# A change to a kernel

A Trainium2 kernel in Tile. Each change is traced through the code before it is run; then its result is given, and at the end why.

## The inputs

From the reference program:

~~~python
D_MODEL = 1024
BATCH = 1
SEQ = 1024
DEPTH = 1
DEC_BATCH = 1
DEC_SEQ = 32
PAST_LEN = 256
CHUNK = 64
GLA_H = 6
GLA_DK = 32
GLA_DV = 64
GLA_RANK = 16
GLA_GATE_NORM = 16.0
HG_H = 5
HG_DK = 64
HG_DV = 64
ML_H = 5
ML_DK = 64
ML_DV = 64
ML_CONV = 4
D_MIX = GLA_H * GLA_DV + HG_H * HG_DV + ML_H * ML_DV
D_FF = 2816
FFN_CONV = 3
EPS = 1e-6
NEG_BIG = -1e30
SPLIT_SIZES = (GLA_H * GLA_DK, GLA_H * GLA_DK, GLA_H * GLA_DV, GLA_RANK, GLA_H * GLA_DV,
               HG_H * HG_DK, HG_H * HG_DK, HG_H * HG_DV, HG_H * HG_DV,
               ML_H * ML_DK, ML_H * ML_DK, ML_H * ML_DV, ML_H, ML_H, ML_H * ML_DV)
N_IN = sum(SPLIT_SIZES)
kernel_name = 'hybrid_gla_hgrn2_mlstm_stream_step'
_drawn_inputs = setup_inputs
def setup_inputs(seed: int = 0) -> dict:
    key = jax.random.key(seed)
    ks = jax.random.split(key, 32)
    def nrm(k, shape, s):
        return s * jax.random.normal(k, shape, jnp.float32)
    def gain(k, shape):
        return 1.0 + 0.05 * jax.random.normal(k, shape, jnp.float32)
    D = D_MODEL
    return {
        'x_prompt': nrm(ks[0], (BATCH, SEQ, D), 1.0),
        'x_sample': nrm(ks[1], (DEC_BATCH, DEC_SEQ, D), 1.0),
        'state_gla': nrm(ks[2], (DEPTH, DEC_BATCH, GLA_H, GLA_DK, GLA_DV), 0.5),
        'state_hgrn': nrm(ks[3], (DEPTH, DEC_BATCH, HG_H, HG_DK, HG_DV), 1.0),
        'state_mlstm_C': nrm(ks[4], (DEPTH, DEC_BATCH, ML_H, ML_DK, ML_DV), 0.1),
        'state_mlstm_n': nrm(ks[5], (DEPTH, DEC_BATCH, ML_H, ML_DK), 0.1),
        'state_mlstm_m': nrm(ks[6], (DEPTH, DEC_BATCH, ML_H), 1.0),
        'cache_mlstm_conv': nrm(ks[7], (DEPTH, DEC_BATCH, ML_CONV - 1, 2 * ML_H * ML_DK), 1.0),
        'cache_ffn_conv': nrm(ks[8], (DEPTH, DEC_BATCH, FFN_CONV - 1, 2 * D_FF), 1.0),
        'g_mix_pre': gain(ks[9], (DEPTH, D)),
        'g_mix_post': gain(ks[10], (DEPTH, D)),
        'g_ffn_pre': gain(ks[11], (DEPTH, D)),
        'g_ffn_post': gain(ks[12], (DEPTH, D)),
        'w_in': nrm(ks[13], (DEPTH, D, N_IN), D ** -0.5),
        'gla_w_gate': nrm(ks[14], (DEPTH, GLA_RANK, GLA_H * GLA_DK), GLA_RANK ** -0.5),
        'gla_b_gate': nrm(ks[15], (DEPTH, GLA_H * GLA_DK), 0.1),
        'hgrn_lb': nrm(ks[16], (DEPTH, HG_H * HG_DK), 0.1),
        'ml_conv_w': nrm(ks[17], (DEPTH, ML_CONV, 2 * ML_H * ML_DK), ML_CONV ** -0.5),
        'ml_conv_b': nrm(ks[18], (DEPTH, 2 * ML_H * ML_DK), 0.01),
        'ml_b_i': nrm(ks[19], (DEPTH, ML_H), 0.1),
        'ml_b_f': jnp.linspace(3.0, 6.0, ML_H, dtype=jnp.float32)[None, :] + nrm(ks[20], (DEPTH, ML_H), 0.1),
        'g_head': gain(ks[21], (DEPTH, D_MIX)),
        'w_out': nrm(ks[22], (DEPTH, D_MIX, D), D_MIX ** -0.5),
        'ffn_w_up': nrm(ks[23], (DEPTH, D, 2 * D_FF), D ** -0.5),
        'ffn_conv_w': nrm(ks[24], (DEPTH, FFN_CONV, 2 * D_FF), FFN_CONV ** -0.5),
        'ffn_conv_b': nrm(ks[25], (DEPTH, 2 * D_FF), 0.01),
        'ffn_w_down': nrm(ks[26], (DEPTH, D_FF, D), D_FF ** -0.5),
    }
def setup_inputs(seed=0):
    import zlib
    import numpy as np
    out = dict(_drawn_inputs(seed))
    spreads = {}
    factors = {'ml_conv_b': 2.765, 'ffn_conv_b': 6.807}
    for name, (base, spread) in spreads.items():
        noise = np.random.default_rng([zlib.crc32(name.encode()), seed]).standard_normal(out[name].shape)
        drawn = base * np.exp(spread * noise) if base else spread * noise
        out[name] = __import__('jax').numpy.asarray(drawn.astype(out[name].dtype))
    for name, factor in factors.items():
        out[name] = (out[name] * factor).astype(out[name].dtype)
    return out
~~~

## The kernel

This version passes the check below. Parts that the changes do not touch are left out, as marked.

~~~python
import heapq
from contextlib import ExitStack
import numpy as np
import concourse.bass as bass
import concourse.tile as tile
from concourse import mybir
from concourse._compat import with_exitstack
F32 = mybir.dt.float32
F32R = mybir.dt.float32r
BF16 = mybir.dt.bfloat16
I32 = mybir.dt.int32
AF = mybir.ActivationFunctionType
ALU = mybir.AluOpType
PSUM = bass.MemoryType.PSUM
# ... lines 15 to 32 left out
PROD = dict(p1=("A11", "B11"), p2=("A12", "B21"), p3=("S4", "B22"), p4=("A22", "T4"), p5=("S1", "T1"),
# ... lines 34 to 44 left out
TC = dict(schedule_with_timeline_sim=True)
# ... lines 46 to 53 left out
def body(ctx: ExitStack, tc: tile.TileContext, a: dict):
# ... lines 55 to 62 left out
    def split(hi, lo, src, eng=None, heng=None):
        if heng is None:
# ... lines 65 to 67 left out
        (eng or pool).tensor_tensor(lo, src, hi.bitcast(F32), op=ALU.subtract)
# ... lines 69 to 108 left out
    def const(name, shape, dt=F32, src=None):
        t = cp.tile(shape, dt, name=name)
        if src is not None:
# ... lines 112 to 191 left out
    HSET = (2, 0, 4, 5)
# ... lines 193 to 221 left out
    def scale_x(g):
        for (u, off, n) in units_of(g):
            x = x_in.pop(u, None)
            x = load_x(u) if x is None else x
# ... lines 226 to 248 left out
    def weights(src, pool_, name, shape, tags=("wr", "wh", "wl"), bufs=(3, 4), eng=None, raw=None, heng=None,
                low=None, kept=False):
        r = raw
        if r is None:
# ... lines 253 to 256 left out
        if kept:
            sp.dma_start(l.bitcast(F32), low.bitcast(F32))
            if heng is None:
# ... lines 260 to 263 left out
        split(h, l, r, eng, heng)
        if low is not None:
            sp.dma_start(low.bitcast(F32), l.bitcast(F32))
        return h, l, r
    def out_units(g, dst, dst_s, rng, src, smp_off=None, rows=slice(0, 128), drows=None):
        t0, pl, sl = GROUPS[g]
        u0, nu = t0 // 128, pl // 128
        drows = rows if drows is None else drows
        sp.dma_start(dst[(slice(u0, u0 + nu), drows) + rng].rearrange("u p n -> p u n"),
                     src[rows, :pl].rearrange("p (u n) -> p u n", n=128))
        if sl:
            so = pl if smp_off is None else smp_off
            sp.dma_start(dst_s[(drows,) + rng], src[rows, so:so + sl])
    def inproj(g, xh, xl, normed, scaled=None):
# ... lines 278 to 282 left out
        def feat(t):
            wh, wl, _ = weights(a["w_feat"][t if t < 9 else t - 1], pa, f"wf{g}_{t}", [128, 8, 128],
                             eng=dve, heng=dve if t in HSET else None, raw=wraw.pop(t, None),
# ... lines 286 to 290 left out
        def conv(j, ps):
# ... lines 292 to 301 left out
            L = W - 3
# ... lines 303 to 310 left out
            ins = dve.scalar_tensor_tensor(o, th[:, :L], 1.0, y, op0=ALU.add, op1=ALU.mult)
# ... lines 312 to 316 left out
            return ins
        def vg_weights(blk):
# ... lines 319 to 321 left out
            for i, (src, ks, low) in enumerate(parts):
                wh, wl, _ = weights(src, pa, f"wt{g}_{blk}_{i}", [128, len(ks), 256 if blk else 282],
                                    raw=wraw.pop((blk, i), None), eng=dve, low=low, kept=g > 0)
# ... lines 325 to 410 left out
        def decays(f, ins):
# ... lines 412 to 426 left out
        def store_k(f, k, rows=slice(0, 128)):
            out_units(g, qkb_d, qkbs_d, (1, SLOT[f], slice(None)), k, None, rows)
# ... lines 429 to 436 left out
        def rows():
# ... lines 438 to 512 left out
        row = rows()
# ... lines 514 to 525 left out
        for t, f in ((4, 1), (5, 2)):
            ps = feat(t)
            q = t1("q", 2)
            ins = silu_q(q, ps, 0)
            store_q(f, q)
            decays(f - 1, ins)
# ... lines 532 to 535 left out
        ins = silu_q(q, ps1, 64)
        store_q(3, q)
        decays(2, ins)
        next(row, None)
        yield
        for t, j in ((10, 0), (11, 1), (12, 2), (13, 3)):
            ins = conv(j, feat(t))
            if j == 0:
                decays(3, ins)
# ... lines 545 to 565 left out
    def mixer(u, g, ci0):
# ... lines 567 to 685 left out
        def level(li, c, sc, lv):
# ... lines 687 to 693 left out
            if c > 1:
                L = Ld[li % 4][:, :, :n]
# ... lines 696 to 702 left out
            else:
                L = k4
# ... lines 705 to 961 left out
    def col_operands(pool_, q, s, between=lambda: None):
# ... lines 963 to 983 left out
        ins = halves("T4", t4)
# ... lines 985 to 1127 left out
    def down_all(ph, p6, gp):
# ... lines 1129 to 1163 left out
        count = [0]
        def raw(name):
            t, b = places[count[0] % 7]
            count[0] += 1
# ... lines 1168 to 1210 left out
        def rows(us):
            return slice(fcol(us[0]), fcol(us[0]) + 384)
        ASRC = dict(p1=lambda k: h_d[2 * k, :, rows(UPPER)], p2=lambda k: h_d[2 * k + 1, :, rows(UPPER)],
                    p4=lambda k: h_d[2 * k + 1, :, rows(LOWER)], p5=lambda k: s_d[k, :, 0], p6=lambda k: s_d[k, :, 3],
                    p7=lambda k: s_d[k, :, 1], p3=lambda k: s_d[k, :, 2])
        BSRC = dict(p1=lambda k: a["w_dn"][2 * k, :, :512], p2=lambda k: a["w_dn"][2 * k + 1, :, :512],
# ... lines 1217 to 1305 left out
        side.append(mixers(g))
    p1s.close()
    p2s = ExitStack()
    p2 = p2s.enter_context(tc.tile_pool(name="p2", bufs=1, side="right"))
    wo = [], [], out_weights(p2)
    p3s = ExitStack()
    x0 = p3s.enter_context(tc.tile_pool(name="p3", bufs=1, side="right")).tile([128, 8, 2, SUBS[0][1]], F32, name="xg0")
    xlate[0] = x0
    n0, n1 = SUBS[0][1], SUBS[1][1]
    smp = DEC // 2
    pool.memset(x0[:, :, 1, smp:smp + 2], 0.0)
    firsts = [outproj(p2, wo, u) for u in RING]
    merge(pipeline(firsts), 27, 3 * NMIX + 2)
    pump(1000)
    last = [outproj(p2, wo, u) for u in (6, 7)]
    for x in (last[0], last[0], last[1]):
        next(x)
    sp.dma_start(x0[:, :, 0, :], xn_d[:, :, 0:n0])
    sp.dma_start(x0[:, :, 1, :smp], xn_d[:, :, HW:HW + smp])
    sp.dma_start(x0[:, :, 1, smp + 2:smp + 130], xn_d[:, :, fcol(4):fcol(5)])
    pws.close()
    mxs.close()
    p4s, p5s, p6s, p7s, p8s, p9s = (ExitStack() for _ in range(6))
    p0 = p4s.enter_context(tc.tile_pool(name="p4r", bufs=1, side="left"))
    p4 = p4s.enter_context(tc.tile_pool(name="p4", bufs=1, side="left"))
    pxs = ExitStack()
    px = [pxs.enter_context(tc.tile_pool(name=f"px0{i}", bufs=1, side="left")) for i in range(2)]
    psf = p4s.enter_context(tc.tile_pool(name="psf", bufs=1, space=PSUM))
    praw += [p0, p4]
    upper.append(psf)
    raw0 = up_raw(0)
    pt = p5s.enter_context(tc.tile_pool(name="p5", bufs=1, side="left"))
    tail.append(lambda name: pt.tile([128, 1024], F32, tag="tail", name=name, bufs=3))
    jks.append(lambda name: pt.tile([128, 512], BF16, name=name))
    next(firsts[-1])
    next(last[0])
    next(last[1])
    ops = up_operands(0, raw0)
    W0 = next(ops)
    X = [col_operands(px, {f"B{k + 1}{j + 1}": x0[:, 4 * k:4 * k + 4, j, :] for k in range(2) for j in range(2)}, 0,
                      lambda: next(ops))]
    p3s.close()
    tp = p6s.enter_context(tc.tile_pool(name="p6", bufs=1, side="left"))
    x1 = tp.tile([128, 8, 2, n1], F32, name="xg1")
    xlate[1] = x1
    sp.dma_start(x1[:, :, 0, :GAP_S - n0], xn_d[:, :, n0:GAP_S])
    sp.dma_start(x1[:, :, 0, SMP - n0:], xn_d[:, :, SMP:HW])
    pool.memset(x1[:, :, 0, GAP_S - n0:SMP - n0], 0.0)
    for x in last:
        next(x)
    p2s.close()
    pas.close()
    pw_ = p7s.enter_context(tc.tile_pool(name="p7", bufs=1, side="right"))
    fhalo = pw_.tile([128, 44, 2], F32, name="fhalo")
    fconv = pw_.tile([128, 44, 4], F32, name="fconv_sb")
    sp.dma_start(fconv, a["fconv"])
    fcache = pw_.tile([128, 44, 2], F32, name="fcache_sb")
    sp.dma_start(fcache, a["fcache"])
    uus = [[pw_.tile([128, 2 + NCOL], F32, name=f"uu{j}") for j in range(2)]]
    for u in uus[0]:
        pool.memset(u[:, 0:2], 0.0)
    px1 = p8s.enter_context(tc.tile_pool(name="px1", bufs=1, side="right"))
    py = []
    X.append(None)
    for i, _ in enumerate(up_all(pw_, W0, X, uus, lambda: py[0])):
        if i < 2:
            next(last[i])
        if i == 1:
            X[1] = col_operands([px1] * 2, {f"B{k + 1}{j + 1}": x1[:, 4 * k:4 * k + 4, j, :] for k in range(2) for j in range(2)}, 1)
            p6s.close()
            p5s.close()
            py.append(p9s.enter_context(tc.tile_pool(name="p9", bufs=1, side="right")))
    pxs.close()
    p10 = pxs.enter_context(tc.tile_pool(name="p10", bufs=1, side="left"))
    gp = p10.tile([128, 1024], F32, name="gp")
    down_all(py[0], p10, gp)
    sp.dma_start(a["p_fc"], fhalo)
    sp.dma_start(a["q_fc"], fcache)
    p9s.close()
    p8s.close()
# ... lines 1386 to 1392 stand in the diff
ENGINES = ("PE", "DVE", "Activation", "Pool", "SP")
WINDOW = 3413.3
PRODUCT = {512: 227.5, 384: 175., 288: 132.5, 282: 131., 274: 127., 256: 119.5}
PACKET = ((4, 9), (32, 9), (128, 13), (256, 18), (512, 27), (1024, 46), (1536, 65), (2048, 84), (4096, 159), (8192, 330), (1 << 16, 2640))
TABLES = {"Ln": 5, "Gelu_apprx_tanh": 11, "Exp": 0, "Tanh": 0, "Square": 0}
def _aps(xs):
    return [a for a in xs if hasattr(a, "bass_ap")]
def _size(a):
    return int(np.prod([x[1] for x in a.ap[1:]]))
def _in_psum(a):
    return bass.MemoryType.PSUM in str(getattr(a.bass_ap.tensor, "space", ""))
def _in_dram(t):
    return bass.MemoryType.DRAM in str(getattr(t, "space", bass.MemoryType.DRAM))
def _region(t, a):
    ap, off = [tuple(x) for x in a.ap], a.bass_ap.offset
    if _in_dram(t):
        runs = [x for x in ap if x[1] > 1]
        last = runs.pop()[1] if runs and runs[-1][0] == 1 else 1
        o = np.array([off], np.int64)
        for s, c in runs:
            o = (o[:, None] + np.arange(c)[None] * s).ravel()
        lo, hi = o // 64, (o + last - 1) // 64
        w = int((hi - lo).max()) + 1
        ix = np.minimum(lo[:, None] + np.arange(w)[None], hi[:, None]).ravel()
        p0, p1 = 0, 128
    else:
        p0, o0 = divmod(off, int(np.prod(t.shape[1:])))
        p1 = p0 + ap[0][1]
        ix = np.array([o0], np.int64)
        for s, c in ap[1:]:
            if c > 1:
                ix = (ix[:, None] + np.arange(c)[None] * s).ravel()
    b = np.zeros(int(ix.max()) // 8 + 1, np.uint8)
    np.bitwise_or.at(b, ix >> 3, (1 << (ix & 7)).astype(np.uint8))
    return p0, p1, int.from_bytes(b.tobytes(), "little")
def _cost(i, e):
    ins, op = _aps(i.ins), i.opcode
    n = max((_size(a) for a in ins + _aps(i.outs)), default=1)
    ps = any(_in_psum(a) for a in ins + _aps(i.outs))
    src = [a for a in ins if _size(a) > 1 and not _in_psum(a)]
    scal = sum(1 for a in ins if _size(a) == 1) if n > 1 else 0
    if e == "DVE":
        single = not ps and len(src) < 2
        lock = 1 if len(src) > 1 or (not ps and op in ("TensorCopy", "TensorScalarPtr")) else 0
        if op == "TensorScalarPtr" and i.is_tensor_tensor_scan:
            d, lock = 142 + 2.11 * n, 1
        elif op == "CopyPredicated":
            s, c = i.outs[0].ap[-1]
            inner = c if s == 1 else 1
            d = 385 if n <= 100 else 950 if n > 400 else 940 if inner <= 2 and n > 300 else 530 if n > 300 or inner <= 2 else 326
        elif op == "Reciprocal":
            d = 45 + 29 * n
        elif op == "Memset":
            d = 58 + .834 * n
        elif single and op in ("TensorCopy", "TensorScalarPtr"):
            d = 156 + .514 * n + 62 * scal
        elif op == "TensorScalarPtr":
            d = (165 if ps else 150) + 1.04 * n + 65 * scal
        else:
            d = (148 if ps else 155) + 1.04 * n
        return d, max(d - 82, 20), lock
    if e == "Activation":
        d = (155 if ps else 192 if op == "TensorCopy" else 200) + .838 * n + 92 * (0 if op == "TensorCopy" else scal)
        return d, d + (60 if len(i.outs) > 1 else -98), 0
    if e == "Pool":
        if op == "TensorTensor":
            d = (550 if n == 1 else 320 + 169 * n) if str(i.op).endswith("pow") else \
                194 if n == 1 else (108 if str(i.op).endswith("subtract") else 179) + 2.2 * n
        else:
            d = 99 + .835 * n if op == "Memset" else 190
        return d, max(d - 65, 20), 1 if src else 2 if ins else 0
    if e == "SP":
        def run(a):
            r = 1
            for s, c in reversed([tuple(x) for x in a.ap][0 if _in_dram(a.bass_ap.tensor) else 1:]):
                if c > 1:
                    if s != r:
                        break
                    r *= c
            return r
        el, tot = min(run(i.outs[0]), run(i.ins[0])), int(np.prod([x[1] for x in i.outs[0].ap]))
# ... lines 1474 to 1476 left out
def _product(i):
    n, mode = _size(i.outs[0]), tuple(i.tile_size)
    f32, tr = str(i.ins[0].dtype).endswith("float32"), bool(i.is_transpose)
    r, c = i.tile_position
    cells = [x * 4 + y for x in range(r // 32, (r + mode[0]) // 32) for y in range(c // 32, (c + mode[1]) // 32)]
    t, off = i.outs[0].bass_ap.tensor, i.outs[0].bass_ap.offset
    bank = (t.name, off % int(np.prod(t.shape[1:])) // 512)
    sums = [(bank, x) for x in range(c // 32, (c + mode[1]) // 32)]
    if mode == (128, 128) or (mode == (128, 32) and not f32) or mode == (32, 128):
        g = PRODUCT.get(n, n / 2.4 + 12) if not f32 else max(n * 2 / 2.4 + 2.5, 60) if tr else 2 * max(n * 2 / 2.4 + 8, 112)
        return g, True, (128, 128) if mode == (128, 32) else mode, cells, (r, sums)
    return (2 if tr else 4) * n / 2.4 + (5 if tr else 10), False, mode, cells, (r, sums)
class Graph:
    def __init__(self, nc, tc):
        trace = nc.cur_bb.bb.instructions
        self.ins, self.eng, self.pred, self.cost, self.mm, self.table, self.pool = [], [], [], [], [], [], []
        self.tags = tags = {f"{k}_{p.name}_{p.id}": (p, m) for p in tc.info.pools for k, m in p.tag_meta.items()}
        regions, acc, inst = {}, {}, {}
        head, heads, order = {}, {}, {}
        for i in trace:
# ... lines 1497 to 1500 left out
            for a, wr in [(a, 0) for a in _aps(i.ins)] + [(a, 1) for a in _aps(i.outs)]:
# ... lines 1502 to 1504 left out
                if t.name not in acc:
                    acc[t.name], inst[t.name] = [], set()
                    order.setdefault(t.tag, []).append(t.name)
                    head[t.name], heads[t.tag] = heads.get(t.tag), n
# ... lines 1509 to 1516 left out
                for q, w, a0, a1, m2 in reversed(acc[t.name]):
                    pe = (e == "PE") + (self.eng[q] == "PE")
# ... lines 1519 to 1525 left out
        self.real = len(self.ins)
        users, tiles, joins = {}, {}, {}
        def follow(key, nodes, name):
            if key not in joins:
                joins[key] = self.node(None, None, dict.fromkeys(nodes, 1))
            for q, wr, *_ in acc[name]:
                if wr:
                    self.pred[q][joins[key]] = 1
        for tag, names in order.items():
# ... lines 1535 to 1545 left out
        for new, old in self.places(trace, tc):
            if old in users:
                for name in tiles.get(new, []):
                    follow(old, users[old], name)
        self.succ = [[] for _ in self.pred]
        for n, pr in enumerate(self.pred):
            for q in pr:
                self.succ[q].append(n)
    def node(self, i, e, pr):
        self.ins.append(i)
        self.eng.append(e)
        self.pred.append(pr)
        self.cost.append(_cost(i, e) if e else (0, 0, 0))
        self.mm.append(_product(i) if e == "PE" else None)
        tag = [getattr(a.bass_ap.tensor, "tag", None) for a in _aps(i.outs)] if e else []
        name = getattr(_aps(i.outs)[0].bass_ap.tensor, "name", "") if e and tag else ""
        pool = self.tags[tag[0]][0].name if tag and tag[0] in self.tags else None
        self.pool.append(next((k for k in AHEAD if name.startswith(k)), pool))
        self.table.append(TABLES.get(str(i.func).split(".")[-1]) if e and i.opcode == "Activation" else None)
        return len(self.ins) - 1
    @staticmethod
    def places(trace, tc):
        at = {i.name: k for k, i in enumerate(trace) if i.opcode == "TilePoolBoundary"}
        events = [(at[b.name], p, opening) for p in tc.info.pools for b, opening in ((p.alloc_inst, 1), (p.release_inst, 0))
                  if b is not None and b.name in at and not _in_dram(p)]
        live, gone, room, total = [], [], {}, 1 << 17
        spans = lambda q: room[q.id] if "left" in str(q.side).lower() else (total - room[q.id][1], total - room[q.id][0])
        sizes = {p.id: sum(m.bufs * m.max_size_bytes // 128 for m in p.tag_meta.values()) for p in tc.info.pools}
        total = 207 * 1024
        for _, p, opening in sorted(events, key=lambda x: x[0]):
            if not opening:
                live.remove(p)
                gone.append(p)
                continue
            base = max((room[q.id][1] for q in live if str(q.space) == str(p.space) and str(q.side) == str(p.side)), default=0)
            room[p.id] = (base, base + sizes[p.id])
            live.append(p)
            a, b = spans(p)
            for q in gone:
                if str(q.space) == str(p.space) and spans(q)[0] < b and a < spans(q)[1]:
                    yield p.id, q.id
    def tails(self):
        deg, out = [len(p) for p in self.pred], []
        st = [n for n, d in enumerate(deg) if d == 0]
        while st:
            n = st.pop()
            out.append(n)
            for s in self.succ[n]:
                deg[s] -= 1
                if deg[s] == 0:
                    st.append(s)
        assert len(out) == len(self.pred)
        tail = [0.] * len(out)
        for n in reversed(out):
            e, far = self.eng[n], 0.
            for s in self.succ[n]:
                lat = 0 if e is None or not self.pred[s][n] or self.eng[s] == e == "PE" else \
                    2100 + self.cost[n][0] if e == "SP" else 204 if e == "PE" else 34
                far = max(far, tail[s] + lat)
            own = self.cost[n][1] if e != "PE" else self.mm[n][0] if self.mm[n][1] else self.mm[n][0] / 3
            tail[n] = far + own
        return [t + AHEAD.get(p, 0) for t, p in zip(tail, self.pool)]
class Clock:
    def __init__(self):
        self.busy, self.cold, self.done = {}, {0}, 0
    def factor(self, t):
        k = int(t // WINDOW)
        while self.done < k:
            self.done += 1
            if self.busy.get(self.done - 1, 0) < .39 * WINDOW:
                self.cold.add(self.done)
        return 2. if k in self.cold else 1.
    def add(self, t, work):
        k = int(t // WINDOW)
        self.busy[k] = self.busy.get(k, 0) + work
    def run(self, t, work):
        while work > 0:
            f, end = self.factor(t), (int(t // WINDOW) + 1) * WINDOW
            part = min(work, (end - t) / f)
            self.add(t, part)
            work -= part
            t = t + part * f if work <= 0 else end + 1e-6
        return t
def play(g, tail, change, slack=None):
    eng, cost, mm = g.eng, g.cost, g.mm
    left, at = [len(p) for p in g.pred], [0.] * len(g.pred)
    wait, ready, seq = ({e: [] for e in ENGINES} for _ in range(3))
    free, clock, cells, mode, table = dict.fromkeys(ENGINES, 0.), Clock(), [0.] * 16, None, 0
    rows, held, seen, known, count = {}, [], [-1] * len(g.pred), dict.fromkeys(ENGINES, -1), 0
    port, queue = {"DVE": 0., "Pool": 0.}, 0.
    start, end = [0.] * len(g.pred), [0.] * len(g.pred)
    pad, slack = [0.] * len(g.pred), slack or {}
    def release(n):
        for s in g.succ[n]:
            if eng[n] is None or eng[s] is None:
                r = end[n]
# ... lines 1642 to 1655 stand in the diff
    for n, p in enumerate(g.pred):
        if not p:
            heapq.heappush(wait[eng[n]], (0., -tail[n], n))
    while True:
        t, e = min(((free[e] if ready[e] else max(free[e], at[wait[e][0][2]]), k) for k, e in enumerate(ENGINES) if ready[e] or wait[e]),
                   default=(None, None))
        if e is None:
            break
        e = ENGINES[e]
        while wait[e] and wait[e][0][0] <= t + 1e-6:
            heapq.heappush(ready[e], heapq.heappop(wait[e])[1:])
        if not ready[e]:
            heapq.heappush(ready[e], heapq.heappop(wait[e])[1:])
        if e == "PE" and len(ready[e]) > 1:
            c = min(heapq.nsmallest(12, ready[e]), key=lambda x: x[0] + (change if mm[x[1]][2] != mode else 0))
            ready[e].remove(c)
            heapq.heapify(ready[e])
        else:
            c = heapq.heappop(ready[e])
# ... lines 1675 to 1681 stand in the diff
        if e == "SP" and queue - t - 1400 > BACKLOG:
            heapq.heappush(ready[e], c)
            free[e] = queue - 1400 - BACKLOG + 5
            continue
        if e == "Pool" and lock and port["DVE"] > t:
            heapq.heappush(ready[e], c)
            free[e] = port["DVE"] + 5
            continue
# ... lines 1690 to 1700 stand in the diff
                cells = [free[e]] * 16
                stop = free[e] + 166
            else:
                f = clock.factor(t)
                for c in cl:
                    cells[c] = t + d * f
                clock.add(t, 14)
                free[e] = t + 14 * f
                stop = t + d * f + 168
        else:
            if e == "DVE" and lock:
                t = max(t, port["Pool"])
                port["DVE"] = t + d
            if e == "Pool" and lock == 1:
                port["Pool"] = t + d
            if g.table[n] not in (None, table):
                table = g.table[n]
                t += 1283
            free[e], stop = t + own, t + d
        if e == "PE":
            rows.update((k, (row, count)) for k in sums)
            seen[n], count = count, count + 1
            if sync > known[e]:
                while held:
                    heapq.heappush(ready[e], held.pop())
        else:
            seen[n] = sync
        known[e] = sync
        start[n], end[n] = t, stop
        seq[e].append(n)
        release(n)
    assert sum(map(len, seq.values())) == g.real
    return start, end, seq, clock
def order(nc, tc):
    g = Graph(nc, tc)
    seq = play(g, g.tails(), CHANGE, SLACK)[2]
    info = mybir.DependencyInfo(mybir.DependencyClass.NoSync, mybir.DependencyReason.DATA)
    for s in seq.values():
        for a, b in zip(s, s[1:]):
            tc.add_manual_dep(g.ins[b], g.ins[a].name, info, reason="order")
def _layout(i):
    f = np.float32
    w_in = np.asarray(i["w_in"])[0]
    sizes = (192, 192, 384, 16, 384, 320, 320, 320, 320, 320, 320, 320, 5, 5, 320)
    at = np.concatenate([[0], np.cumsum(sizes)])
    gq, gk, gv, gg, gr, hq, hf, hi, hg, mq, mk, mv, mi, mf, mo = (w_in[:, at[j]:at[j + 1]] for j in range(15))
    ft = [gq[:, :128], np.hstack([gq[:, 128:], hq[:, 256:]]), gk[:, :128], np.hstack([gk[:, 128:], hf[:, 256:]]),
          hq[:, :128], hq[:, 128:256], hf[:, :128], hf[:, 128:256],
          np.hstack([mq[:, 256:], mk[:, 256:]]),
          mq[:, :128], mq[:, 128:256], mk[:, :128], mk[:, 128:256]]
    w_feat = np.stack([np.ascontiguousarray(t.reshape(8, 128, 128).transpose(1, 0, 2)) for t in ft])
    of_plane = np.concatenate([np.concatenate([np.arange(64 * h, 64 * h + 64) for h in VORDER]), np.arange(704, 1024)])
    wv = np.hstack([gv, hi, mv])[:, of_plane]
    wt = np.hstack([wv, np.hstack([gr, hg, mo])[:, of_plane]]).reshape(2, 4, 128, 8, 256)
    wt = wt.transpose(3, 0, 2, 1, 4)
    w_tok = np.ascontiguousarray(wt[1:])
    w_tok0 = np.hstack([wv[:, :256], gg, mf, mi]).reshape(8, 128, 282).transpose(1, 0, 2)
    w_out = np.asarray(i["w_out"])[0][of_plane].reshape(8, 128, 1024)
    w_up = np.ascontiguousarray(np.asarray(i["ffn_w_up"])[0].reshape(8, 128, 44, 128).transpose(2, 1, 0, 3))
    w_dn = np.asarray(i["ffn_w_down"])[0].reshape(NF, 128, 1024)
    vecs = np.zeros((128, 12), f)
    bg = np.asarray(i["gla_b_gate"])[0]
    vecs[:, 0] = bg[:128]
    vecs[:64, 3] = bg[128:]
    lb = np.asarray(i["hgrn_lb"])[0]
    vecs[:, 5], vecs[:, 6], vecs[64:, 7] = lb[:128], lb[128:256], lb[256:]
    vecs[:, 8] = 1.0 / 16
    vecs[:, 9:12] = 1.0
    vecs[:64, 11] = 1.0 / 16
    gcols = np.hstack([np.asarray(i["g_ffn_pre"])[0].reshape(8, 128).T,
                       np.asarray(i["g_head"])[0][of_plane].reshape(8, 128).T])
    grows = np.stack([np.asarray(i["g_mix_post"])[0], np.asarray(i["g_ffn_post"])[0], np.asarray(i["g_mix_pre"])[0]])
    wg = np.zeros((128, 192), f)
    wg[64:80] = np.asarray(i["gla_w_gate"])[0]
    def qk_tiles(v):
        v = np.asarray(v)
        o = np.zeros((128, 5) + v.shape[:-1], f)
        vt = np.moveaxis(v, -1, 0)
        o[:, 0], o[:, 1], o[:64, 4] = vt[:128], vt[128:256], vt[256:320]
        o[:, 2], o[:, 3], o[64:, 4] = vt[320:448], vt[448:576], vt[576:640]
        return o
    mconv = np.concatenate([qk_tiles(np.asarray(i["ml_conv_w"])[0]), qk_tiles(np.asarray(i["ml_conv_b"])[0])[:, :, None]], 2)
    mcache = qk_tiles(np.asarray(i["cache_mlstm_conv"])[0, 0])
    def ff_tiles(v):
        v = np.asarray(v)
        return np.moveaxis(v.reshape(v.shape[:-1] + (44, 128)), (-1, -2), (0, 1))
    fconv = np.concatenate([ff_tiles(np.asarray(i["ffn_conv_w"])[0]), ff_tiles(np.asarray(i["ffn_conv_b"])[0])[:, :, None]], 2)
    fcache = ff_tiles(np.asarray(i["cache_ffn_conv"])[0, 0])
    s_gh = np.zeros((128, 4, 64), f)
    sg, sh = np.asarray(i["state_gla"])[0, 0], np.asarray(i["state_hgrn"])[0, 0]
    s_gh[:, 0] = sg[:4].reshape(128, 64)
    s_gh[:64, 1] = sg[4:].reshape(64, 64)
    s_gh[:, 2], s_gh[:, 3], s_gh[64:, 1] = sh[:2].reshape(128, 64), sh[2:4].reshape(128, 64), sh[4]
    s_c = np.zeros((128, 3, 65), f)
    c, n = np.asarray(i["state_mlstm_C"])[0, 0], np.asarray(i["state_mlstm_n"])[0, 0]
    cn = np.concatenate([c, n[:, :, None]], 2)
    s_c[:, 0], s_c[:, 1], s_c[:64, 2] = cn[:2].reshape(128, 65), cn[2:4].reshape(128, 65), cn[4]
    s_m = np.asarray(i["state_mlstm_m"])[0, 0].reshape(5, 1)
    rowb = np.zeros((128, 2), f)
    rowb[96:101, 0] = np.asarray(i["ml_b_f"])[0]
    rowb[32:37, 1] = np.asarray(i["ml_b_i"])[0]
    p = np.arange(128)[:, None] % 64
    col = np.arange(64)[None, :]
    def lev(c):
        return (p // (2 * c) == col // (2 * c)) & (p % (2 * c) < c) & (col % (2 * c) >= c)
    masks = np.stack([lev(16), lev(8), lev(4), lev(2), lev(1), p == col], 1).astype(np.int32)
    cf = np.zeros((128, 880), f)
    cf[:, 0:64] = np.where(p <= col, 0.0, -1e30)
    cf[:, 64:448] = (np.arange(384) % 64 != 0)[None, :]
    for h in range(5):
# ... lines 1811 to 1815 left out
    r = dict(xp=np.asarray(i["x_prompt"])[0], xs=np.asarray(i["x_sample"])[0], w_feat=w_feat, w_tok0=w_tok0, w_tok=w_tok, w_out=w_out,
             w_up=w_up, w_dn=w_dn, vecs=vecs, gcols=gcols, grows=grows, wg=wg, mconv=mconv, mcache=mcache, fconv=fconv,
             fcache=fcache, s_gh=s_gh, s_c=s_c, s_m=s_m, rowb=rowb, masks=masks, cf=cf)
    return {k: np.ascontiguousarray(v) for k, v in r.items()}
# ... lines 1820 to 1855 left out
~~~

## The check

Each version is built for the chip and then run in the instruction-level simulator with its race detector on. The run must end, and the outputs must be finite and agree with the reference within bounds. A version can fail by a data race, a semaphore race, a deadlock, NaN or inf, wrong values, a read of memory that it has not written, or a refusal by the build. The simulator fills memory that was never written with NaN and refuses most reads of bytes that still belong to an earlier tile. Tile gives a tile its slot at its first write; tiles of one tag take their slots in the order in which the code first writes them, while other ready work may be reordered; a deadlock over slots is found when the kernel is built. The race detector takes semaphore waits and drains, with what follows from them, as order. Queue order serves between TensorE's matmuls and transposes, except in the row-tile case below; on another engine it does not order a compute instruction's write after an earlier compute instruction's read, whatever the distance. It also counts as data races, when nothing orders them, two engines on one PSUM bank and 32-partition quadrant, reads included; two matmuls from different row tiles of one tiling mode into one bank and quadrant; and two Pool instructions in which different Q7 cores both read or both write the same 16 partitions, the cores being counted from each operand's start partition. A wait on an engine's compute instruction covers its earlier compute instructions. Most reads of SBUF or PSUM bytes last written under another tensor's name are refused, padding included.

## Change 1, to the kernel above

~~~diff
--- before.py
+++ after.py
@@ -1386,7 +1386,7 @@
     p7s.close()
     pxs.close()
     p4s.close()
-CHANGE = 1000.
+CHANGE = 1500.
 BACKLOG = 2000.
 SLACK = {"PE": 1000.}
 AHEAD = {"mx": 10000., "psm": 10000., "pdx0": 1400., "pdx1": 700., "pdw0": 1400., "pdw1": 700., "pt": 130000.}
@@ -1642,14 +1642,13 @@
             elif eng[s] == eng[n] == "PE" or not g.pred[s][n]:
                 r = start[n] + 1e-3
             else:
-                r = end[n] + (94 if eng[s] == "PE" else 34)
+                r = end[n] + {"PE": 94, "Pool": 94}.get(eng[s], 34)
             if r > at[s]:
                 at[s], pad[s] = r, 0 if eng[n] == eng[s] else slack.get(eng[s], 0)
             left[s] -= 1
             if left[s] == 0:
                 if eng[s] is None:
                     start[s] = end[s] = at[s]
-                    seen[s] = max(seen[q] for q in g.pred[s])
                     release(s)
                 else:
                     heapq.heappush(wait[eng[s]], (at[s] + pad[s], -tail[s], s))
@@ -1675,7 +1674,7 @@
         n = c[1]
         t = max(t, at[n])
         d, own, lock = cost[n]
-        sync = max([known[e]] + [seen[q] for q in g.pred[n] if eng[q] != "PE" or e != "PE"])
+        sync = max([known[e]] + [seen[q] for q, p in g.pred[n].items() if p and eng[q] and (eng[q] != "PE" or e != "PE")])
         if e == "PE" and any(k in rows and rows[k][0] != mm[n][4][0] and rows[k][1] > sync for k in mm[n][4][1]):
             held.append(c)
             continue
@@ -1690,11 +1689,11 @@
         if e == "SP":
             free[e] = t + own
             queue = max(t + 1400, queue) + d
-            stop = queue + 1250
+            stop = queue + 2050
         elif e == "PE":
             d, wide, m, cl, (row, sums) = mm[n]
             if mode not in (None, m):
-                t = max(t, max(cells) + (93 if mode == (128, 128) else 45))
+                t = max(t, max(cells) + (93 if mode == (128, 128) else 150))
             mode, t = m, max([t] + [cells[c] for c in cl])
             if wide:
                 free[e] = clock.run(t, d)
~~~

### Trace

1. The hunks, in order.
- H1: `CHANGE` goes from 1000 to 1500; it feeds the PE pick in `play`.
- H2: model latency into a Pool consumer goes from 34 to 94.
- H3: `seen[s] = max(seen[q] for q in g.pred[s])` is removed for join nodes (`eng[s] is None`).
- H4: `sync` now takes only predecessors with flag `p` true and a real engine.
- H5: the model's DMA completion goes from `queue + 1250` to `queue + 2050`.
- H6: the mode-switch gap after a tiled mode goes from 45 to 150.
No tile, pool tag, shape, operand or semaphore in `body` changes. All hunks act on `seq`, which `order` turns into NoSync edges on five queues.

2. What `seq` controls. `order` chains `s[i]` to `s[i+1]` with `tc.add_manual_dep(..., NoSync, ...)`. These edges fix queue order. The data waits still come from Tile's tile access history. A new order can therefore fail through a cycle with slot or pool dependencies, a PSUM row-tile conflict, or an assert inside `play`.

3. H1, H2, H5, H6: can an instruction be emitted before a predecessor? `release` does `left[s] -= 1`, and a node enters `wait` only when `left[s] == 0`. With two predecessors, `left` runs 2, 1, 0, and the push happens on the last release whatever `r` is. All five chains are cut from one global pop order, which is topological over `g.pred`. H1 picks only among `ready["PE"]`. The timing constants cannot invert a modelled edge.

4. A deadlock over slots? Slot reuse enters `g.pred` through `follow(key, nodes, name)`, which makes every writer of the new tile depend on a join of the old users: `self.pred[q][joins[key]] = 1`. Pool reuse enters through `follow(old, users[old], name)`. H3 keeps `start[s] = end[s] = at[s]` and `release(s)`, so joins still gate their successors. The tag loop at lines 1535 to 1545 is left out, so its completeness is not visible. The printed code shows no edge removed.

5. H3 and H4: the row-tile guard. The Trainium skill, PSUM — Partial Sum Buffer, states that different row tiles may not access one bank at the same time and that software must synchronise them. The guard is `rows[k][0] != mm[n][4][0] and rows[k][1] > sync`, keyed on `(bank, x)` with `bank = (t.name, off ... // 512)`. Does the change let a matmul through earlier?
- Old: `sync` is the maximum over `known[e]` and all non-PE predecessors, joins and flag-0 edges included.
- New: the maximum runs over a subset of those, so at equal state the new `sync` is at most the old one.
- Example: a row-0 matmul has `count` 40 and a row-64 matmul targets the same key. `known["PE"]` is 35, a join carries 41 and a flagged DVE predecessor carries 38. The old `sync` is 41 and the matmul issues. The new `sync` is 38, 40 > 38 holds, and the matmul is held.
The guard is stricter, and it now counts only edges that `release` treats as completion waits. H3 alone leaves join `seen` at -1, and H4 excludes joins anyway, so the two agree.

6. Types in H4. `g.pred[n].items()` needs a dict. `self.pred[q][joins[key]] = 1`, `dict.fromkeys(nodes, 1)` and `g.pred[s][n]` show dicts. `[known[e]]` keeps `max` non-empty. `.get(eng[s], 34)` is reached only with a real engine, since the `None` case is taken first.

7. Can the stricter hold strand a matmul and trip `assert sum(map(len, seq.values())) == g.real`? `held` empties only when a later PE issue has `sync > known[e]`.
- A conflict key carries the tile's own `t.name`, so the earlier row-tile write is into the same tile instance.
- A join on that tile's writers gathers users of the older tile in the slot, and every writer of the tile shares it. Its PE count therefore lies below that of any write into the new tile. In step 5's example a slot join could not carry 41, so that case needs a flag-0 edge.
- Dropping joins still lowers `known["PE"]` at times, and lowers the `seen` passed on by other engines. A held matmul is freed when another matmul waits on a DVE, Activation, Pool or SP instruction that follows a count at or above the conflicting one.
- Stranding needs all remaining PE work to depend on held matmuls. The mixer's matmul lines are left out, so this is neither shown nor excluded. `merge(pipeline(firsts), ...)` puts output-projection matmuls alongside as candidates for raising `known`.

8. Other races under a new order. Cross-engine use of one bank within a tile is serialised by Tile's bank tracking, and same-engine write-after-read on a tile gets Tile's wait; neither depends on `seq`. For PE pairs in one row tile, the Trainium skill, TensorE: Matmul & The Clock Gate, states that matmuls start and end in program order. That `play`'s own order keeps the accumulation order within a tile rests on the edges at lines 1516 to 1525, partly left out and untouched.

9. Weighing. No printed line gives a certain fault. The possible ones, ranked by when they are met, are the stranding assert in `play` (a build failure), a slot cycle not modelled in the hidden lines, and a row-tile PSUM conflict. The riskiest new access is a reordered matmul from another row tile into a shared bank. It is closed by the guard `rows[k][1] > sync`, which H4 tightens. The forecast is a pass.

Verdict before the run: it passes the check (chance of passing: 80 in 100).

### Result

The version passed the check. It also gave the right result on a Trainium2 chip.

## Why change 1 passed

A near version failed with a data race:

~~~text
PsumBankConflict: PSUM bank conflict (core 0): PE WRITE(og7_8352) and the earlier PE WRITE(og7_8352) both use PSUM bank 5, partitions 64-95, and nothing orders them: the earlier instruction is PE instruction #4910 and engine PE is only synchronized with PE instructions through #4897. PSUM collision: two Tensor Engine matmuls from different row tiles (stationary operands at SBUF partitions 0 and 64, tiling mode 64x64) write the same PSUM bank quadrant (partitions 64-127 and 64-127) without ordering. The PE array runs different row tiles of one tiling mode concurrently; on trn2 this is NRT error 1004 (PSUM_COLLISION) at 4 or more fp32 columns per matmul and silently wrong sums at 1-2 columns.
[cut]
~~~

From that version to this one:

~~~diff
--- before.py
+++ after.py
@@ -1632,5 +1632,5 @@
     wait, ready, seq = ({e: [] for e in ENGINES} for _ in range(3))
     free, clock, cells, mode, table = dict.fromkeys(ENGINES, 0.), Clock(), [0.] * 16, None, 0
-    rows, held, seen, past, known, count = {}, [], [-1] * len(g.pred), [-1] * len(g.pred), dict.fromkeys(ENGINES, -1), 0
+    rows, held, seen, known, count = {}, [], [-1] * len(g.pred), dict.fromkeys(ENGINES, -1), 0
     port, queue = {"DVE": 0., "Pool": 0.}, 0.
     start, end = [0.] * len(g.pred), [0.] * len(g.pred)
@@ -1650,6 +1650,4 @@
                 if eng[s] is None:
                     start[s] = end[s] = at[s]
-                    seen[s] = max(seen[q] for q in g.pred[s])
-                    past[s] = max([-1] + [past[q] for q in g.pred[s] if eng[q] != "PE"])
                     release(s)
                 else:
@@ -1677,9 +1675,5 @@
         t = max(t, at[n])
         d, own, lock = cost[n]
-        sync = max([known[e]] + [past[q] if e == "PE" else seen[q] for q, p in g.pred[n].items() if p and (eng[q] != "PE" or e != "PE")])
-        if e == "PE" and sync > known[e] and sync > 4890 and known[e] < 4930:
-            print("DBG", g.ins[n].name, count, sync, known[e], t)
-            for q, p in g.pred[n].items():
-                if (past if eng[q] is None else seen)[q] > 4880: print("  pred", q, p, eng[q], seen[q], past[q], start[q], end[q], g.ins[q].name if g.ins[q] is not None else None, [ (x, eng[x], seen[x],past[x]) for x in g.pred[q]][:20] if eng[q] is None else "")
+        sync = max([known[e]] + [seen[q] for q, p in g.pred[n].items() if p and eng[q] and (eng[q] != "PE" or e != "PE")])
         if e == "PE" and any(k in rows and rows[k][0] != mm[n][4][0] and rows[k][1] > sync for k in mm[n][4][1]):
             held.append(c)
@@ -1730,5 +1724,5 @@
                     heapq.heappush(ready[e], held.pop())
         else:
-            seen[n] = past[n] = sync
+            seen[n] = sync
         known[e] = sync
         start[n], end[n] = t, stop
~~~

The change only alters the queue order that `play` computes. The weak place is two matmuls from different row tiles writing one PSUM bank and quadrant. Queue order does not separate them; the Trainium skill, PSUM — Partial Sum Buffer, leaves that to software, and the message agrees.

The guard `rows[k][1] > sync` holds the second matmul until `sync` covers the first, so `sync` must not overstate what PE has waited for. The term `and eng[q]` removes one source of overstatement: join nodes, which model slot and pool reuse, contribute nothing.

The near version lacked that term and gave joins values through `past[s] = max([-1] + [past[q] ...])` and `seen[s] = max(...)`. It already filtered on `p`, so joins are the only difference in `sync`. A shared join cannot exceed the count of its own tile's writes, so the inflated value likely came through `known[e] = sync`, or through another engine's value. The model issued the second write to `og7_8352` while PE was synchronized only through #4897, 13 short of the earlier write #4910 in bank 5. Why that join matched no real wait is not printed.

The kernel before the change also counted joins. No printed line protected it; likely its old timing constants gave an order that avoided such a pair.

The trace in hindsight. Step 5 decided it: the new `sync` runs over a subset, so the row-tile guard is stricter, and step 9 named that guard.

Step 7 underweighted joins. Its bound on a join shared by one tile's writers holds, but it then pointed to a flag-0 edge and treated the lower `known["PE"]` only as a stranding risk. The near version excluded flag-0 edges and still raced, so dropping joins is the protection.

Steps 4, 7 and 8 rested on left-out lines: the tag loop, the mixer's matmuls and the overlap edges. The result settles, for this order, that the assert held and no slot cycle formed.

To carry over. When a kernel's own scheduler orders row-tile matmuls into a shared PSUM bank by tracking what PE has synchronized with, check that the tracked value rises only through edges from real instructions, not through modelled slot or pool joins. Recheck this whenever timing constants change the order.
